# A change to a kernel

A Trainium2 kernel in Tile for eight cores. Each change is traced through the code before it is run; then its result is given, and at the end why.

## The inputs

From the reference program:

~~~python
D_MODEL = 1024
BATCH = 1
SEQ = 256
DEPTH = 1
N_BRANCH = 4
BRANCH_W = D_MODEL // 4
POOL_WINDOWS = (2, 4, 8, 16)
POOL_GROUPS = len(POOL_WINDOWS)
POOL_GW = BRANCH_W // POOL_GROUPS
SG_HEADS = 4
SG_CHUNK = 128
SG_HD = BRANCH_W // SG_HEADS
CONV_WIDTH = 31
ATT_HEADS = 4
ATT_HD = BRANCH_W // ATT_HEADS
ATT_BLOCK = 128
COL_SIZES = (
    BRANCH_W,
    2 * BRANCH_W,
    2 * BRANCH_W,
    BRANCH_W,
    BRANCH_W,
    BRANCH_W,
    ATT_HEADS,
    N_BRANCH * D_MODEL,
)
COL_TOTAL = int(sum(COL_SIZES))
COL_SPLITS = tuple(int(i) for i in np.cumsum(COL_SIZES)[:-1])
N_EXPERTS = 64
TOP_K = 6
N_GROUPS = 8
TOPK_GROUPS = 4
EXPERT_FF = 256
SHARED_FF = 256
ROUTE_SCALE = 2.5
MOE_CHUNK = 128
EPS = 1e-6
N_MOD = 6
kernel_name = "hybrid_pool_sgmlp_conformer_fox_moe_adaln"
_drawn_inputs = setup_float32
def setup_float32(seed: int = 0) -> dict:
    key = jax.random.key(0)
    ks = jax.random.split(key, 32)
    f32 = jnp.float32
    n = lambda i, shape: jax.random.normal(ks[i], shape, dtype=f32)
    L, D, E = DEPTH, D_MODEL, N_EXPERTS
    return {
        "x": n(0, (BATCH, SEQ, D)),
        "c": n(1, (BATCH, D)),
        "w_in": n(2, (L, D, COL_TOTAL)) * D ** -0.5,
        "b_f": 3.0 + 0.5 * n(3, (L, ATT_HEADS)),
        "pool_w": n(4, (L, POOL_GROUPS, POOL_GW, POOL_GW)) * POOL_GW ** -0.5,
        "pool_scale": 1.0 + 0.1 * n(5, (L, BRANCH_W)),
        "sg_ln_g": 1.0 + 0.1 * n(6, (L, BRANCH_W)),
        "sg_ln_b": 0.02 * n(7, (L, BRANCH_W)),
        "sg_w": n(8, (L, SG_HEADS, SG_CHUNK, SG_CHUNK)) * (0.5 * SG_CHUNK ** -0.5),
        "sg_b": 1.0 + 0.1 * n(9, (L, SG_HEADS, SG_CHUNK)),
        "conv_w": n(10, (L, CONV_WIDTH, BRANCH_W)) * CONV_WIDTH ** -0.5,
        "conv_b": 0.02 * n(11, (L, BRANCH_W)),
        "conv_ln_g": 1.0 + 0.1 * n(12, (L, BRANCH_W)),
        "conv_ln_b": 0.02 * n(13, (L, BRANCH_W)),
        "w_branch": n(14, (L, N_BRANCH, BRANCH_W, D)) * BRANCH_W ** -0.5,
        "w_out": n(15, (L, D, D)) * D ** -0.5,
        "mix_norm_g": 1.0 + 0.1 * n(16, (L, D)),
        "ffn_norm_g": 1.0 + 0.1 * n(17, (L, D)),
        "ada_w": n(18, (L, D, N_MOD * D)) * (0.5 * D ** -0.5),
        "ada_b": 0.02 * n(19, (L, N_MOD * D)),
        "router_w": n(20, (L, D, E)) * D ** -0.5,
        "router_bias": 0.01 * n(21, (L, E)),
        "exp_w1": n(22, (L, E, D, EXPERT_FF)) * D ** -0.5,
        "exp_w3": n(23, (L, E, D, EXPERT_FF)) * D ** -0.5,
        "exp_w2": n(24, (L, E, EXPERT_FF, D)) * EXPERT_FF ** -0.5,
        "shared_w1": n(25, (L, D, SHARED_FF)) * D ** -0.5,
        "shared_w3": n(26, (L, D, SHARED_FF)) * D ** -0.5,
        "shared_w2": n(27, (L, SHARED_FF, D)) * SHARED_FF ** -0.5,
        "final_norm_g": 1.0 + 0.1 * n(28, (D,)),
    }
def setup_float32(seed=0):
    import zlib
    import numpy as np
    out = dict(_drawn_inputs(seed))
    spreads = {}
    factors = {'sg_ln_g': 3.095, 'sg_ln_b': 26.535, 'conv_b': 3.527, 'conv_ln_b': 3.761}
    for name, (base, spread) in spreads.items():
        noise = np.random.default_rng([zlib.crc32(name.encode()), seed]).standard_normal(out[name].shape)
        drawn = base * np.exp(spread * noise) if base else spread * noise
        out[name] = __import__('jax').numpy.asarray(drawn.astype(out[name].dtype))
    for name, factor in factors.items():
        out[name] = (out[name] * factor).astype(out[name].dtype)
    return out
def setup_inputs():
    return {k: jnp.asarray(v).astype(jnp.bfloat16) for k, v in setup_float32(0).items()}
~~~

## The kernel

This version passes the check below. Parts that the changes do not touch are left out, as marked.

~~~python
from contextlib import ExitStack
import numpy as np
import ml_dtypes
import concourse.bass as bass
from concourse import mybir
A8 = ("core_a", "core_b", "hbm")
HEAD = ("core_a", "core_b")
BF = mybir.dt.bfloat16
F32 = mybir.dt.float32
ALU = mybir.AluOpType
AF = mybir.ActivationFunctionType
AX = mybir.AxisListType
EPS = 1e-6
CAP = 64
def input_shard_spec():
    return {
        "c": (None, A8),
        "ada_w": (None, A8, None),
        "sg_ln_g": (None, A8),
        "sg_ln_b": (None, A8),
        "sg_w": (None, HEAD, None, None),
        "sg_b": (None, HEAD, None),
# ... lines 23 to 34 left out
def _constants():
# ... lines 36 to 46 left out
    for g, w in enumerate((2, 4, 8, 16)):
        P = ((t[:, None] > t[None, :] - w) & (t[:, None] <= t[None, :])).astype(np.float64)
        P = P / np.minimum(t + 1, w)[None, :]
# ... lines 50 to 53 left out
def kernel(tc, ins, outs):
    nc = tc.nc
    out = outs[0]
    G = [list(range(8))]
# ... lines 58 to 62 left out
    V, S, T, P, D = nc.vector, nc.scalar, nc.tensor, nc.gpsimd, nc.sync
    stack = ExitStack()
    with tc.sbuf_pool(name="sb", bufs=1) as sb, \
            tc.tile_pool(name="ps", bufs=4, space=bass.MemoryType.PSUM) as pp:
        early = stack.enter_context(tc.sbuf_pool(name="early", bufs=1))
        cnt = [0, 0]
        def tile(shape, dt=F32, name=None):
            cnt[0] += 1
            return sb.tile(shape, dt, name=name or f"t{cnt[0]}")
        def etile(shape, dt=F32, name=None):
            cnt[0] += 1
            return early.tile(shape, dt, name=name or f"t{cnt[0]}")
        def psum(shape, dt=F32, tag=None):
            if tag is None:
                cnt[1] += 1
                tag = ("ps", "acc")[cnt[1] % 2]
            return pp.tile(shape, dt, tag=tag, name=tag)
        Wall = tile([128, 8, 6144], BF, "w_all")
        W13 = Wall[:, :, 0:4096].rearrange("p e (k m f) -> p e k m f", k=8, m=2)
        W2 = Wall[:, :, 4096:6144].rearrange("p e (k f) -> p e k f", k=2)
        room = [7 * 6144 + 6144]
        def wview(n):
            room[0] -= n
            e, o = divmod(room[0], 6144)
            if o + n > 6144:
                room[0] = (e + 1) * 6144 - n
                raise ValueError((e, o, n))
            return Wall[:, e, o:o + n]
# ... lines 91 to 97 left out
        S.dma_start(out=cact_in[:], in_=ins["c"].rearrange("a p -> p a"))
        S.activation(dummy[:], dummy[:], AF.Silu)
        x_sb = wview(2048).rearrange("p (a d) -> p a d", a=2)
        ada1 = wview(2048)
        xin = ins["x"][0].rearrange("(a p) d -> p a d", p=128)
        D.dma_start(out=x_sb[:, 0, :], in_=xin[:, 0, :])
        D.dma_start(out=x_sb[:, 1, :], in_=xin[:, 1, :])
        D.dma_start(out=ada1[:, 0:1024], in_=ins["ada_w"][0, :, 0:1024])
        D.dma_start(out=ada1[:, 1024:2048], in_=ins["ada_w"][0, :, 1024:2048])
# ... lines 107 to 112 left out
        S.dma_start(out=vrow[0:48, :], in_=ins["ada_b"][0].rearrange("(m j) -> m j", j=128))
        S.dma_start(out=vrow[48:56, :], in_=ins["mix_norm_g"][0].rearrange("(m j) -> m j", j=128))
        S.dma_start(out=vrow[56:64, :], in_=ins["ffn_norm_g"][0].rearrange("(m j) -> m j", j=128))
        S.dma_start(out=vrow[64:72, :], in_=ins["final_norm_g"].rearrange("(m j) -> m j", j=128))
        wi = ins["w_in"][0].rearrange("(k p) c -> p k c", p=128)
        wTM = wview(768).rearrange("p (k c) -> p k c", k=8)
        wT1 = etile([128, 8, 97], BF, "wT1")
        wT2 = wview(1024).rearrange("p (k c) -> p k c", k=8)
        with nc.allow_non_contiguous_dma(reason="one column"):
            D.dma_start(out=wT1[:, :, 96:97], in_=wi[:, :, bass.ds(hd + 2048, 1)])
        D.dma_start(out=wT1[:, :, 0:32], in_=wi[:, :, bass.ds(pid * 32 + 768, 32)])
        D.dma_start(out=wT1[:, :, 32:64], in_=wi[:, :, bass.ds(pid * 32 + 1024, 32)])
        D.dma_start(out=wT1[:, :, 64:96], in_=wi[:, :, bass.ds(pid * 32 + 256, 32)])
        D.dma_start(out=wTM[:, :, 0:32], in_=wi[:, :, bass.ds(pid * 32 + 512, 32)])
        D.dma_start(out=wTM[:, :, 32:64], in_=wi[:, :, bass.ds(pid * 32, 32)])
        D.dma_start(out=wTM[:, :, 64:96], in_=wi[:, :, bass.ds(pid * 32 + 1792, 32)])
        D.dma_start(out=wT2[:, :, 0:64], in_=wi[:, :, bass.ds(hd * 64 + 1280, 64)])
        D.dma_start(out=wT2[:, :, 64:128], in_=wi[:, :, bass.ds(hd * 64 + 1536, 64)])
        small = etile([32, 2], BF, "small")
        cbr = etile([1, 32], BF, "cbr")
        cwr = etile([31, 32], BF, "cwr")
        lngb = etile([128, 2, 2], BF, "lngb")
        bf_t = etile([1, 1], BF, "bf_t")
        sgw = etile([128, 128], BF, "sgw")
        sgb = etile([1, 128], BF, "sgb")
        pmat = etile([128, 384], BF, "pmat")
        pw = etile([64, 4, 64], BF, "pw")
        psc = etile([64, 4], BF, "psc")
        ident_f = etile([128, 128], F32, "ident_f")
        mhalf = tile([128, 2], F32, "mhalf")
        P.memset(mhalf[:], -0.5)
        def rsq(dst, src):
            P.tensor_tensor(dst, src, mhalf[:, 0:dst.shape[1]], ALU.pow)
        Ypad = etile([128, 292], BF, "Ypad")
        P.memset(Ypad[:], 0.0)
        zr = etile([1, 256], F32, "zr")
        P.memset(zr[:], 0.0)
        ones_f = tile([1, 128], F32, "ones_f")
        P.memset(ones_f[:], 1.0)
        cw4f = etile([128, 8], F32, "cw4f")
        P.memset(cw4f[:], 0.0)
        with nc.allow_non_contiguous_dma(reason="small vectors"):
            P.dma_start(out=sgw[:], in_=ins["sg_w"][0, 0])
            P.dma_start(out=cwr[:], in_=ins["conv_w"][0])
            P.dma_start(out=bf_t[:], in_=ins["b_f"][:, :])
            P.dma_start(out=cbr[:], in_=ins["conv_b"][:, :])
        wG = Wall[:, 5, 2048:6144].rearrange("p (k n c) -> p k n c", k=8, n=4)
        def load_gate(n):
            for k in range(0, 8, 4):
                D.dma_start(out=wG[:, k:k + 4, n, :], in_=wi[:, k:k + 4, bass.ds(pid * 128 + (2052 + 1024 * n), 128)])
        load_gate(0)
        load_gate(3)
        wb0 = etile([64, 4, 128], BF, "wb0")
        D.dma_start(out=wb0[:], in_=ins["w_branch"][0, 0].rearrange("(g c) d -> c g d", g=4))
        room[0] = 7 * 6144
        ada2 = wview(4096)
# ... lines 169 to 186 left out
        D.dma_start(out=sw2[:], in_=ins["shared_w2"][0])
        def load_pair(e0):
            for e in (e0, e0 + 1):
                for m, nm in enumerate(("exp_w1", "exp_w3")):
                    v = ins[nm][0, e].rearrange("(k p) f -> p k f", p=128)
                    for k in range(0, 8, 2):
                        D.dma_start(out=W13[:, e, k:k + 2, m, :], in_=v[:, k:k + 2])
            for h in range(2):
                for e in (e0, e0 + 1):
                    v = ins["exp_w2"][0, e].rearrange("(k p) f -> p k f", p=128)
                    for k in range(2):
                        D.dma_start(out=W2[:, e, k, 512 * h:512 * h + 512], in_=v[:, k, 512 * h:512 * h + 512])
# ... lines 199 to 215 left out
        ul_all = tile([128, 8, 130], F32, "ul_all")
        frecv = [tile([128, 8, 128], BF, f"frecv{t}") for t in range(2)]
        x3b_t = [tile([128, 130], mybir.dt.uint16, f"x3b{t}") for t in range(2)]
        x3all_t = [tile([128, 8, 130], mybir.dt.uint16, f"x3all{t}") for t in range(2)]
        x3b, x3all = [t[:].bitcast(BF) for t in x3b_t], [t[:].bitcast(BF) for t in x3all_t]
        man = ExitStack()
        shared = [e1_all, e1b_all, gv_all, *yall, mgT_all, x2all, ul_all, *frecv, *x3all_t]
        with tc.collective(replica_groups=G, shared_outs=[t[:] for t in shared], sems=15) as cc:
            def bcast(sem, o, i, **kw):
                inc = cc.remote_dma_broadcast_einops(o, i, remote_sem=cc.sems[sem], **kw)
                cc.wait_inc(cc.sems[sem], inc, acquire=[o])
            E = mybir.EngineType
            man.enter_context(tc.manual_schedule(engines={E.PE, E.Activation, E.DVE, E.Pool}))
            def warm(n, tag="acc"):
                ps = psum([128, 512], F32, tag)
                for i in range(n):
                    T.matmul(ps[:], ones_b[:], wz[:], start=True, stop=True)
            c_act = etile([128, 1], BF, "c_act")
            xss = etile([128, 2], F32, "xss")
            xn = wview(2048).rearrange("p (a d) -> p a d", a=2)
            xrs = etile([128, 2], F32, "xrs")
            S.activation(c_act[:], cact_in[:], AF.Silu)
            warm(8)
            S.activation(xn[:, 0, :], x_sb[:, 0, :], AF.Square, accum_out=xss[:, 0:1])
            V.scalar_tensor_tensor(xn[:, 1, :], x_sb[:, 1, :], 1.0, x_sb[:, 1, :], ALU.mult, ALU.mult,
                                   accum_out=xss[:, 1:2])
            V.tensor_scalar(xrs[:], xss[:], 1.0 / 1024, EPS, ALU.mult, ALU.add)
            rsq(xrs[:], xrs[:])
            e1p = psum([128, 16])
            for j in range(16):
                T.matmul(e1p[:, j:j + 1], ada1[:, 128 * j:128 * j + 128], c_act[:], start=True, stop=True)
            V.tensor_copy(e1_in[:], e1p[:])
            bcast(0, e1_all[:], e1_in[:], repeat="R p f -> S p R f")
            with nc.allow_non_contiguous_dma(reason="small vectors"):
                P.dma_start(out=sgb[:], in_=ins["sg_b"][0])
                P.dma_start(out=small[:, 0:1], in_=ins["sg_ln_g"].rearrange("a p -> p a"))
                P.dma_start(out=small[:, 1:2], in_=ins["sg_ln_b"].rearrange("a p -> p a"))
                P.dma_start(out=pmat[:], in_=pm_d[bass.ds(hd, 1), :, :].rearrange("a p f -> (a p) f"))
            with nc.allow_non_contiguous_dma(reason="small vectors"):
                P.dma_start(out=lngb[:, 0, :], in_=ins["conv_ln_g"][0].rearrange("(j q) -> q j", j=2))
                P.dma_start(out=lngb[:, 1, :], in_=ins["conv_ln_b"][0].rearrange("(j q) -> q j", j=2))
                P.dma_start(out=pw[:], in_=ins["pool_w"][0].rearrange("g c d -> c g d"))
                P.dma_start(out=psc[:], in_=ins["pool_scale"][0].rearrange("(g c) -> c g", g=4))
            for t in range(2):
                V.tensor_scalar(xn[:, t, :], x_sb[:, t, :], xrs[:, t:t + 1], None, ALU.mult)
            P.tensor_copy(ident_f[:], ident)
            vps = psum([128, 72], BF, "ps")
            T.transpose(vps[:], vrow[:], ident[0:72, 0:72])
            vcol = tile([128, 72], F32, "vcol")
            S.activation(vcol[:], vps[:], AF.Copy)
            xT = []
            for g in range(2):
                xT.append(psum([128, 4, 256], BF, "acc"))
            for t in range(2):
                for k in range(8):
                    T.transpose(xT[k // 4][:, k % 4, 128 * t:128 * t + 128], xn[:, t, 128 * k:128 * k + 128], ident)
            xo = tile([128, 2, 128], BF, "xo")
            V.tensor_copy(xo[:], x_sb[:, :, bass.ds(pid * 128, 128)])
            xop = psum([128, 256], BF, "ps")
            for t in range(2):
                T.transpose(xop[:, 128 * t:128 * t + 128], xo[:, t, :], ident)
            warm(3)
            m1 = etile([128, 16], F32, "m1")
            V.tensor_reduce(m1[:], e1_all[:].rearrange("p r f -> p f r"), AX.X, ALU.add)
            V.tensor_tensor(m1[:], m1[:], vcol[:, 0:16], ALU.add)
            A1 = etile([128, 8], F32, "A1")
            V.scalar_tensor_tensor(A1[:], m1[:, 8:16], 1.0, vcol[:, 48:56], ALU.add, ALU.mult)
            hT = [etile([128, 256], BF, f"hT{k}") for k in range(8)]
            for k in range(8):
                kk = (k % 2) * 4 + k // 2
                src = xT[kk // 4][:, kk % 4, :]
                if k % 2 == 0:
                    V.tensor_scalar(hT[kk][:], src, A1[:, kk:kk + 1], m1[:, kk:kk + 1], ALU.mult, ALU.add)
                else:
                    S.activation(hT[kk][:], src, AF.Identity, bias=m1[:, kk:kk + 1], scale=A1[:, kk:kk + 1])
            xTo = tile([128, 256], F32, "xTo")
            V.tensor_copy(xTo[:], xop[:])
            p1 = psum([128, 256], F32, "acc")
            tm = psum([128, 2, 96], F32, "ps")
            p2 = psum([128, 256], F32, "ps")
# ... lines 296 to 321 left out
            tg = etile([32, 256], F32, "tg")
            S.activation(tg[:], p1[32:64, :], AF.Tanh, scale=0.5)
            V.scalar_tensor_tensor(Ypad[96:128, 32:288], tg[:], 1.0, p1[0:32, :], ALU.add, ALU.mult)
            for jj in range(3):
                lag = 3 - jj
                V.tensor_copy(Ypad[32 * jj:32 * jj + 32, 32 + lag:288 + lag], Ypad[96:128, 32:288])
            fa = etile([1, 256], F32, "fa")
            S.activation(fa[:], p1[96:97, :], AF.Softplus, bias=bff[:], scale=-1.0)
            upl = etile([128, 2, 32], BF, "upl")
            vat = etile([128, 2, 32], BF, "vat")
# ... lines 332 to 337 left out
            ncum = etile([1, 256], F32, "ncum")
            co = psum([128, 2, 32], F32, "acc")
            for t in range(2):
                for i in range(8):
                    off = 32 - 4 * (7 - i) + 128 * t
                    T.matmul(co[:, t, :], Ypad[:, off:off + 128], sd[:, i, :], start=(i == 0), stop=False)
                T.matmul(co[:, t, :], ones_b[0:1, :], cbr[:], start=False, stop=True)
            V.tensor_scalar(qT[:], p2[0:64, :], 0.125, None, ALU.mult)
            V.tensor_copy(kT[:], p2[64:128, :])
# ... lines 347 to 354 left out
            warm(3)
            sp = psum([128, 128], F32, "acc")
            T.matmul(sp[:], qT[:, 0:128], kT[:, 0:128], start=True, stop=False)
            T.matmul(sp[:], ident, negm, start=False, stop=False)
            T.matmul(sp[:], ones_f[:], ncum[:, 0:128], start=False, stop=True)
            sp2 = psum([128, 256], F32, "acc")
            T.matmul(sp2[:], qT[:, 128:256], kT[:], start=True, stop=False)
            T.matmul(sp2[:, 128:256], ident, negm, start=False, stop=False)
            T.matmul(sp2[:], ones_f[:], ncum[:], start=False, stop=True)
            V.tensor_copy(upl[:], tm[:, :, 32:64])
            V.tensor_copy(vat[:], tm[:, :, 64:96])
# ... lines 366 to 368 left out
            sm = etile([128, 2], F32, "sm")
            V.tensor_reduce(mx[:, 0:1], sp[:], AX.X, ALU.max, negate=True)
            smf = etile([32, 2], F32, "smf")
            rs_sb = etile([32, 128], F32, "rs_sb")
            V.tensor_copy(smf[:], small[:])
            V.tensor_copy(rs_sb[:], r2[:])
            V.tensor_reduce(mx[:, 1:2], sp2[:], AX.X, ALU.max, negate=True)
            V.scalar_tensor_tensor(rs_sb[:], r1[:], smf[:, 1:2], rs_sb[:], ALU.mult, ALU.add)
            S.activation(pr[:, 0:128], sp[:], AF.Exp, bias=mx[:, 0:1], accum_out=sm[:, 0:1])
            S.activation(pr[:, 128:384], sp2[:], AF.Exp, bias=mx[:, 1:2], accum_out=sm[:, 1:2])
            S.activation(dummy[:], dummy[:], AF.Silu)
            po = psum([128, 256], F32, "ps")
            T.matmul(po[0:32, :], upl[:, 0, :], pmat[:, 0:256], start=True, stop=False)
            T.matmul(po[0:32, 128:256], upl[:, 1, :], pmat[:, 256:384], start=False, stop=True)
            wb0s = etile([64, 4, 128], BF, "wb0s")
            pwT = etile([64, 4, 64], BF, "pwT")
            P.tensor_tensor(wb0s[:], wb0[:], psc[:].unsqueeze(2).to_broadcast([64, 4, 128]), ALU.mult)
            pps = psum([64, 4, 64], BF, "ps")
            for g in range(4):
                T.transpose(pps[:, g, :], pw[:, g, :], ident[0:64, 0:64])
            def gate_mm(n):
                ps = psum([128, 256], F32, "ps")
                for k in range(8):
                    T.matmul(ps[:], wG[:, k, n, :], hT[k][:], start=(k == 0), stop=(k == 7))
                return ps
            tgt = {}
            def gate_act(n, ps):
                tgt[n] = etile([128, 256], BF, f"tgt{n}")
                S.activation(tgt[n][:], ps[:], AF.Tanh, scale=0.5)
            gp0 = gate_mm(0)
            S.activation(pwT[:], pps[:], AF.Copy)
            gate_act(0, gp0)
            V.reciprocal(sm[:], sm[:])
            V.tensor_scalar(prb[:, 0:128], pr[:, 0:128], sm[:, 0:1], None, ALU.mult)
            V.tensor_scalar(prb[:, 128:384], pr[:, 128:384], sm[:, 1:2], None, ALU.mult)
            sag = etile([128, 2, 2], F32, "sag")
            srs = etile([128, 2], F32, "srs")
            sst = etile([128, 2, 6], F32, "sst")
            cag = etile([128, 2, 2], F32, "cag")
            crs = etile([128, 2], F32, "crs")
            yn = etile([128, 2, 256], BF, "yn")
            cst_ = etile([128, 2, 6], F32, "cstat")
            tp = psum([128, 384], BF, "acc")
            for i in range(3):
                T.transpose(tp[:, 128 * i:128 * i + 128], prb[:, 128 * i:128 * i + 128], ident)
            gp3 = gate_mm(3)
            gate_act(3, gp3)
            for t in range(2):
                V.bn_stats(sst[:, t, :], gv_all[:, :, t, :])
            pT = etile([128, 384], BF, "pT")
            V.tensor_copy(pT[:], tp[:])
            V.tensor_copy(ysrc[0][:], po[0:32, :])
            bcast(2, yall[0][:], ysrc[0][:], repeat="R (p j) f -> S (R p) j f", sizes={"j": 2})
            for t in range(2):
                V.bn_aggr(sag[:, t, :], sst[:, t, :])
            V.tensor_scalar(srs[:], sag[:, :, 1], EPS, None, ALU.add)
            rsq(srs[:], srs[:])
            ao = psum([128, 256], F32, "acc")
            T.matmul(ao[0:32, :], vat[:, 0, :], pT[:, 0:256], start=True, stop=False)
            T.matmul(ao[0:32, 128:256], vat[:, 1, :], pT[:, 256:384], start=False, stop=True)
            for t in range(2):
                V.bn_stats(cst_[:, t, :], yall[2][:, :, t, :])
            V.tensor_copy(ysrc[3][:], ao[0:32, :])
            bcast(4, yall[3][:], ysrc[3][:], repeat="R (p j) f -> S (R p) j f", sizes={"j": 2})
            for t in range(2):
                V.bn_aggr(cag[:, t, :], cst_[:, t, :])
            V.tensor_scalar(crs[:], cag[:, :, 1], EPS, None, ALU.add)
            vh = etile([128, 2, 32], BF, "vh")
            for t in range(2):
                V.tensor_scalar(vh[:, t, :], gvs[:, t, :], sag[:, t, 0:1], srs[:, t:t + 1], ALU.subtract, ALU.mult)
            rsq(crs[:], crs[:])
            e2p = psum([128, 32], F32, "ps")
            for j in range(32):
                T.matmul(e2p[:, j:j + 1], ada2[:, 128 * j:128 * j + 128], c_act[:], start=True, stop=True)
            gp1 = gate_mm(1)
            so = psum([32, 256], F32, "acc")
            for t in range(2):
                T.matmul(so[:, 128 * t:128 * t + 128], vh[:, t, :], wsT[:], start=True, stop=True)
            S.activation(e1b_in[:], e2p[:], AF.Copy)
            bcast(5, e1b_all[:], e1b_in[:], repeat="R p f -> S p R f")
            gate_act(1, gp1)
            st_sb = etile([32, 2, 128], F32, "st_sb")
            V.scalar_tensor_tensor(st_sb[:], so[:].rearrange("c (t s) -> c t s", t=2), smf[:, 0:1],
                                   rs_sb[:].unsqueeze(1).to_broadcast([32, 2, 128]), ALU.mult, ALU.add)
            V.tensor_tensor(ysrc[1][:], st_sb[:].rearrange("c t s -> c (t s)"), ug[:], ALU.mult)
            bcast(3, yall[1][:], ysrc[1][:], repeat="R (p j) f -> S (R p) j f", sizes={"j": 2})
            fps = psum([128, 2, 128], F32, "ps")
            for g in range(4):
                for j in range(2):
                    T.matmul(fps[32 * g:32 * g + 32, j, :], pwT[:, g, j::2], wb0s[:, g, :], start=True, stop=True)
            wbf = etile([128, 2, 128], BF, "wbf")
            S.activation(wbf[:], fps[:], AF.Copy)
            gate_act(2, gate_mm(2))
            for t in range(2):
                V.tensor_scalar(yn[:, t, :].rearrange("p (r c) -> p r c", r=8), yall[2][:, :, t, :], cag[:, t, 0:1],
                                crs[:, t:t + 1], ALU.subtract, ALU.mult)
            lnf = etile([128, 2, 2], F32, "lnf")
            V.tensor_copy(lnf[:], lngb[:])
            prod = {}
            def branch(n):
                bp = psum([128, 256], F32, "acc")
                for j in range(2):
                    w = wbf[:, j, :] if n == 0 else wb[:, n - 1, j, :]
                    y = yln if n == 2 else yall[n]
                    T.matmul(bp[:], w, y[:, j, :], start=(j == 0), stop=(j == 1))
                prod[n] = etile([128, 256], F32, f"prod{n}")
                V.scalar_tensor_tensor(prod[n][:], tgt[n][:], 1.0, bp[:], ALU.add, ALU.mult)
            branch(0)
            branch(3)
            ynp = psum([128, 2, 256], BF, "acc")
            yln = etile([128, 2, 256], BF, "yln")
            for j in range(2):
                for t in range(2):
                    T.transpose(ynp[:, j, 128 * t:128 * t + 128], yn[:, t, 128 * j:128 * j + 128], ident)
            for j in range(2):
                S.activation(yln[:, j, :], ynp[:, j, :], AF.Silu, scale=lnf[:, 0, j:j + 1], bias=lnf[:, 1, j:j + 1])
            V.tensor_tensor(prod[0][:], prod[0][:], prod[3][:], ALU.add)
            branch(1)
            V.tensor_tensor(prod[0][:], prod[0][:], prod[1][:], ALU.add)
            branch(2)
            V.tensor_tensor(mgT[:], prod[0][:], prod[2][:], ALU.add)
            bcast(6, mgT_all[:].rearrange("q j f -> q (j f)") if False else mgT_all[:], mgT[:],
                  repeat="R (p j) f -> S (R p) j f", sizes={"j": 8})
            m2 = tile([128, 4, 8], F32, "m2")
            V.tensor_reduce(m2[:].rearrange("p a b -> p (a b)"), e1b_all[:].rearrange("p r f -> p f r"), AX.X, ALU.add)
            V.tensor_tensor(m2[:].rearrange("p a b -> p (a b)"), m2[:].rearrange("p a b -> p (a b)"), vcol[:, 16:48], ALU.add)
            A2 = tile([128, 8], F32, "A2")
# ... lines 496 to 505 left out
            GMF = tile([128, 3, 128], F32, "GMF")
# ... lines 507 to 509 left out
            wos = tile([128, 8, 128], BF, "wos")
            P.tensor_tensor(wos[:, 5:8], wo[:, 5:8], GMF[:, 0, :].unsqueeze(1).to_broadcast([128, 3, 128]), ALU.mult)
            V.tensor_tensor(wos[:, 0:5], wo[:, 0:5], GMF[:, 0, :].unsqueeze(1).to_broadcast([128, 5, 128]), ALU.mult)
            V.tensor_copy(own[:, 2:3], A2[:, bass.ds(pid, 1)])
            rwA = tile([128, 64], F32, "rwA")
            V.tensor_scalar(rwA[:], rw[:, bass.ds(pid, 1), :].rearrange("p a e -> p (a e)"), own[:, 2:3], None, ALU.mult)
            onef = tile([128, 1], F32, "onef")
            V.memset(onef[:], 1.0)
            rb5 = tile([128, 64], F32, "rb5")
            V.tensor_scalar(rb5[:], rbias[:], 0.5, None, ALU.add)
            warm(4)
            mtp = psum([128, 256], F32, "acc")
            for k in range(8):
                T.matmul(mtp[:], wos[:, k, :], mgT_all[:, k, :], start=(k == 0), stop=(k == 7))
            mxp = psum([128, 256], F32, "acc")
            def mx_mm(t):
                for k in range(8):
                    T.matmul(mxp[:, 128 * t:128 * t + 128], mgT_all[:, k, 128 * t:128 * t + 128], wos[:, k, :],
                             start=(k == 0), stop=(k == 7))
            mx_mm(0)
            x2T = tile([128, 256], F32, "x2T")
            V.tensor_tensor(x2T[:], mtp[:], xTo[:], ALU.add)
            xqT = tile([128, 256], F32, "xqT")
            S.activation(xqT[:], x2T[:], AF.Square)
            up = psum([128, 2, 65], F32, "ps")
            for t in range(2):
                T.matmul(up[:, t, 0:64], x2T[:, 128 * t:128 * t + 128], rwA[:], start=True, stop=True)
            for t in range(2):
                T.matmul(up[:, t, 64:65], xqT[:, 128 * t:128 * t + 128], onef[:], start=True, stop=True)
            V.tensor_copy(ul[:], up[:])
            bcast(8, ul_all[:], ul[:].rearrange("p t e -> p (t e)"), repeat="R p f -> S p R f")
            mx_mm(1)
            x2s = tile([128, 2, 128], F32, "x2s")
            V.tensor_tensor(x2s[:].rearrange("p a d -> p (a d)"), mxp[:], xo[:].rearrange("p a d -> p (a d)"), ALU.add)
            V.tensor_copy(x2b[:], x2s[:])
            bcast(7, x2all[:], x2b[:], repeat="R p t f -> S p R t f")
            xq = tile([128, 128], F32, "xq")
            c0p = psum([128, 64], F32, "ps")
            for k in range(8):
                T.matmul(c0p[:], B2[:, k:k + 1].to_broadcast([128, 128]), rwf[:, k, :], start=(k == 0), stop=(k == 7))
            c0 = tile([128, 64], F32, "c0")
            V.tensor_copy(c0[:], c0p[:])
            warm(6)
            us = tile([128, 2, 65], F32, "us")
            rs2 = tile([128, 2], F32, "rs2")
            ulv = ul_all[:].rearrange("p r (t e) -> p t e r", t=2)
            V.tensor_reduce(rs2[:], ulv[:, :, 64, :], AX.X, ALU.add)
            V.tensor_scalar(rs2[:], rs2[:], 1.0 / 1024, EPS, ALU.mult, ALU.add)
            rsq(rs2[:], rs2[:])
            dg = tile([128, 2, 128], BF, "dg")
            for t in range(2):
                P.tensor_scalar(dg[:, t], ident, rs2[:, t:t + 1], None, ALU.mult)
            V.tensor_reduce(us[:, :, 0:64], ulv[:, :, 0:64, :], AX.X, ALU.add)
            sc = tile([128, 2, 64], F32, "sc")
            for t in range(2):
                V.scalar_tensor_tensor(sc[:, t, :], us[:, t, 0:64], rs2[:, t:t + 1], c0[:], ALU.mult, ALU.add)
            S.activation(sc[:], sc[:], AF.Tanh, scale=0.5)
            x2n = tile([128, 2, 8, 128], BF, "x2n")
            P.tensor_scalar(x2n[:, 0], x2all[:, :, 0, :], rs2[:, 0:1], None, ALU.mult)
            warm(8)
            h2T = [tile([128, 256], BF, f"h2T{k}") for k in range(8)]
            def h2_part(ks):
                for k in ks:
                    ps = psum([128, 256], F32, "ps")
                    for t in range(2):
                        T.matmul(ps[:, 128 * t:128 * t + 128], x2all[:, k, t, :], dg[:, t], start=True, stop=True)
                    S.activation(h2T[k][:], ps[:], AF.Identity, bias=B2[:, k:k + 1], scale=A2[:, k:k + 1])
                    warm(1)
            h2_part(range(8))
            sel = tile([128, 2, 64], F32, "sel")
            V.scalar_tensor_tensor(sel[:], sc[:], 0.5, rb5[:].unsqueeze(1).to_broadcast([128, 2, 64]), ALU.mult, ALU.add)
            selg = sel[:].rearrange("p t (g e) -> p (t g) e", e=8)
# ... lines 582 to 612 left out
            T.matmul(pps[:, 0:8], tri_s, emb[:, 0, :], start=True, stop=True)
            T.matmul(pps[:, 8:16], ones_b[:], emb[:, 0, :], start=True, stop=False)
            T.matmul(pps[:, 8:16], tri_s, emb[:, 1, :], start=False, stop=True)
            T.matmul(pps[:, 16:24], ones_b[:], emb[:, 0, :], start=True, stop=False)
            T.matmul(pps[:, 16:24], ones_b[:], emb[:, 1, :], start=False, stop=True)
            cntf = tile([128, 8], F32, "cntf")
            S.activation(x2n[:, 1], x2all[:, :, 1, :], AF.Copy, scale=rs2[:, 1:2])
            warm(1)
            wsc = tile([128, 2, 64], F32, "wsc")
# ... lines 622 to 631 left out
            fsend = [late.tile([128, 8, 128], BF, name=f"fsend{t}") for t in range(2)]
            def build(n):
                S01 = late.tile([128, 2, n, CAP], BF, name=f"S01_{n}", tag=f"S01_{n}")
                for t in range(2):
                    V.tensor_tensor(S01[:, t], iota.unsqueeze(1).to_broadcast([128, n, CAP]),
                                    posm[:, t, :].unsqueeze(2).to_broadcast([128, n, CAP]), ALU.is_equal)
                return S01
            def selt(S01, n):
                SelG = late.tile([128, 2, n, CAP], BF, name=f"SelG_{n}", tag=f"SelG_{n}")
                SelT = late.tile([128, n // 2, 256], BF, name=f"SelT_{n}", tag=f"SelT_{n}")
                for t in range(2):
                    P.tensor_tensor(SelG[:, t], S01[:, t], gto[:, t, :].unsqueeze(2).to_broadcast([128, n, CAP]), ALU.mult)
                ps = psum([128, n // 2, 256], BF, "ps")
                for t in range(2):
                    for q in range(n // 2):
                        T.transpose(ps[:, q, 128 * t:128 * t + 128],
                                    SelG[:, t, 2 * q:2 * q + 2, :].rearrange("p e c -> p (e c)"), ident)
                V.tensor_copy(SelT[:], ps[:])
                return SelT
            def gather(Sel, n):
                X = []
                for k in range(8):
# ... lines 654 to 656 left out
                    xk = late.tile([128, n * CAP], BF, name=f"X{k}_{n}", tag=f"X{k}_{n}")
                    if k % 2 == 0:
                        V.tensor_scalar(xk[:], ps[:], A2[:, k:k + 1], B2[:, k:k + 1], ALU.mult, ALU.add)
                    else:
                        S.activation(xk[:], ps[:], AF.Identity, bias=B2[:, k:k + 1], scale=A2[:, k:k + 1])
                    X.append(xk)
                return X
            def ffn(q, X, parts=((0, 1),), between=None):
                ab = psum([128, 2, 2, 2, CAP], F32, "ps")
                th = wk.tile([128, 2, 128], F32, tag="th", name="th")
                hid = wk.tile([128, 2, 2, CAP], BF, tag="hid", name="hid")
# ... lines 668 to 681 left out
                return hid
            def down_h(q, hid, yb, h, split=False):
                o = 512 * h
                if split:
# ... lines 686 to 703 left out
            def down(q, hid):
                yb = wk.tile([128, 1024], BF, tag="yb", name="yb")
                for h in range(2):
                    down_h(q, hid, yb, h)
                return yb
            def combine(yb, ST, acc, last=False, order=((0, 0), (1, 0), (0, 1), (1, 1))):
                for t, h in order:
                    T.matmul(acc[t][h][:], ST[:, 128 * t:128 * t + 128], yb[:, 512 * h:512 * h + 512],
                             start=False, stop=last)
            S01 = build(8)
            sa = psum([128, 256], F32, "ps")
# ... lines 715 to 722 left out
            X = gather(S01, 8)
            for t in range(2):
                V.tensor_scalar(em[:, t, :], msel[:, t, :], etop[:, t, 5:6], None, ALU.is_ge)
            for t in range(2):
                V.scalar_tensor_tensor(wsc[:, t, :], sc[:, t, :], 1.0, em[:, t, :], ALU.add, ALU.mult,
                                       accum_out=wsum[:, t:t + 1])
            V.reciprocal(wsum[:], wsum[:])
            gto = tile([128, 2, 8], F32, "gto")
            for t in range(2):
                V.tensor_scalar(gto[:, t, :], wsc[:, t, bass.ds(pid * 8, 8)], wsum[:, t:t + 1], 2.5, ALU.mult, ALU.mult)
            hid0 = ffn(0, X)
            acc = [[psum([128, 512], F32, "acc") for _ in range(2)] for _ in range(2)]
            for t in range(2):
                for h in range(2):
                    T.matmul(acc[t][h][:], shb[:, 128 * t:128 * t + 128], sw2[:, 512 * h:512 * h + 512], start=True, stop=False)
            SelT = selt(S01, 8)
            hid1 = ffn(1, X)
            y0 = down(0, hid0)
            hid2 = ffn(2, X)
            combine(y0, SelT[:, 0], acc)
            y1 = down(1, hid1)
            uc = tile([128, 24], F32, "uc")
# ... lines 745 to 760 left out
            un = tile([128, 2], F32, "un")
            V.tensor_scalar(ub[:], us_[:], 0.5, None, ALU.is_ge, ALU.add, accum_out=un[:, 0:1])
            V.scalar_tensor_tensor(ub[:], us_[:], -9.0, ua[:], ALU.add, ALU.subtract)
            V.tensor_scalar(ub[:], ub[:], 0.0, None, ALU.max)
# ... lines 765 to 767 left out
            y2 = []
            def mid():
                combine(y1, SelT[:, 1], acc)
                y2.append(down(2, hid2))
            hid3 = ffn(3, X, parts=((0,), (1,)), between=mid)
            combine(y2[0], SelT[:, 2], acc)
            y3 = wk.tile([128, 1024], BF, tag="yb", name="yb")
            down_h(3, hid3, y3, 0, split=True)
            down_h(3, hid3, y3, 1, split=True)
            def unit(i):
                e = nc.values_load(cmi[0:1, bass.ds(i, 1)], engines=(E.PE, E.DVE), min_val=0, max_val=7)
                pc = late.tile([128, 2], F32, name="pc", tag="pc")
                V.tensor_scalar(pc[:].unsqueeze(2), posm[:, :, bass.ds(e, 1)], r64[:, bass.ds(i, 1)], None, ALU.subtract)
                Su, Gu = (late.tile([128, 2, CAP], BF, name=n, tag=n) for n in ("Su", "Gu"))
                for t in range(2):
                    V.tensor_scalar(Su[:, t], iota, pc[:, t:t + 1], None, ALU.is_equal)
                for t in range(2):
                    V.tensor_scalar(Gu[:, t], Su[:, t], gto[:, t, bass.ds(e, 1)], None, ALU.mult)
                Xu = late.tile([128, 8, CAP], BF, name="Xu", tag="Xu")
                for g in range(2):
                    ps = psum([128, 4, CAP], F32, "ps")
                    for kk in range(4):
                        for t in range(2):
                            T.matmul(ps[:, kk, :], x2n[:, t, 4 * g + kk, :], Su[:, t], start=(t == 0), stop=(t == 1))
                    for kk in range(4):
                        k = 4 * g + kk
                        if g == 0:
                            V.tensor_scalar(Xu[:, k, :], ps[:, kk, :], A2[:, k:k + 1], B2[:, k:k + 1], ALU.mult, ALU.add)
                        else:
                            S.activation(Xu[:, k, :], ps[:, kk, :], AF.Identity, bias=B2[:, k:k + 1], scale=A2[:, k:k + 1])
                pst = psum([64, 256], BF, "ps")
                for t in range(2):
                    T.transpose(pst[:, 128 * t:128 * t + 128], Gu[:, t, :], ident)
                STu = late.tile([64, 256], BF, name="STu", tag="STu")
                V.tensor_copy(STu[:], pst[:])
                ab = psum([64, 2, 256], F32, "ps")
                for k in range(8):
                    T.matmul(ab[:].rearrange("p m f -> p (m f)"), Xu[:, k, :],
                             W13[:, bass.ds(e, 1), k].rearrange("p a m f -> p (a m f)"), start=(k == 0), stop=(k == 7))
                thu = late.tile([64, 256], F32, name="thu", tag="thu")
                hb = late.tile([64, 256], BF, name="hb", tag="hb")
                S.activation(thu[:], ab[:, 0, :], AF.Silu)
                V.tensor_tensor(hb[:], thu[:], ab[:, 1, :], ALU.mult)
                hps = psum([128, 2, CAP], BF, "ps")
                for f in range(2):
                    T.transpose(hps[:, f, :], hb[:, 128 * f:128 * f + 128], ident[0:64, 0:64])
                hu = late.tile([128, 2, CAP], BF, name="hu", tag="hu")
                V.tensor_copy(hu[:], hps[:])
                yu = late.tile([64, 1024], BF, name="yu", tag="yu")
                for h in range(2):
                    yp = psum([64, 512], F32, "ps")
                    for f in range(2):
                        T.matmul(yp[:], hu[:, f, :], W2[:, bass.ds(e, 1), f, 512 * h:512 * h + 512].rearrange("p a f -> p (a f)"),
                                 start=(f == 0), stop=(f == 1))
                    if h == 0:
                        V.tensor_copy(yu[:, 0:512], yp[:])
                    else:
                        S.activation(yu[:, 512:1024], yp[:], AF.Copy)
                combine(yu, STu, acc)
            man.close()
            nu = nc.values_load(cmi[0:1, 24:25], min_val=0, max_val=24)
            with tc.If(nu > 0):
                unit(0)
                with tc.If(nu > 1):
                    with tc.For_i(1, nu, 1) as i:
                        unit(i)
            man.enter_context(tc.manual_schedule(engines={E.PE, E.Activation, E.DVE, E.Pool}))
            combine(y3, SelT[:, 3], acc, last=True, order=((0, 0), (1, 0), (0, 1), (1, 1)))
            def fview(t, h):
                return fsend[t][:, 4 * h:4 * h + 4, :]
            def evac(t, h, eng):
                a = acc[t][h][:].rearrange("p (r d) -> p r d", r=4)
                if eng is V:
                    V.tensor_copy(fview(t, h), a)
                else:
                    S.activation(fview(t, h), a, AF.Copy)
            evac(0, 0, V)
            evac(1, 0, S)
            warm(8, "ps")
            evac(0, 1, V)
            evac(1, 1, S)
            for t in range(2):
                bcast(9 + t, frecv[t][:], fsend[t][:], rearrange="R p S f -> S p R f")
            x3 = tile([128, 2, 128], F32, "x3")
            rs3 = tile([128, 2], F32, "rs3")
            fos = []
            for t in range(2):
                fo = psum([128, 128], F32, "ps")
                for r in range(8):
                    T.matmul(fo[:], ident, frecv[t][:, r, :], start=(r == 0), stop=(r == 7))
                fos.append(fo)
            for t in range(2):
                V.tensor_tensor(x3[:, t, :], fos[t][:], GMF[:, 1, :], ALU.mult)
                V.tensor_tensor(x3[:, t, :], x3[:, t, :], x2s[:, t, :], ALU.add)
                S.activation(xq[:], x3[:, t, :], AF.Square, accum_out=x3b[t][:, 128:130].bitcast(F32))
                P.tensor_tensor(x3b[t][:, 0:128], x3[:, t, :], GMF[:, 2, :], ALU.mult)
                bcast(11 + t, x3all_t[t][:], x3b_t[t][:], repeat="R p f -> S p R f")
            o = [late.tile([128, 8, 128], BF, name=f"o{t}") for t in range(2)]
            def ss3(t):
                V.tensor_reduce(rs3[:, t:t + 1], x3all[t][:, :, 128:130].bitcast(F32).rearrange("p r f -> p f r"), AX.X, ALU.add)
                V.tensor_scalar(rs3[:, t:t + 1], rs3[:, t:t + 1], 1.0 / 1024, EPS, ALU.mult, ALU.add)
                rsq(rs3[:, t:t + 1], rs3[:, t:t + 1])
            def store(t):
                for h in range(2):
                    ov, iv = o[t][:, 4 * h:4 * h + 4], x3all[t][:, 4 * h:4 * h + 4, 0:128]
                    V.tensor_scalar(ov, iv, rs3[:, t:t + 1], None, ALU.mult)
                    (D, S)[h].dma_start(out=out[0, 128 * t:128 * t + 128, 512 * h:512 * h + 512],
                                        in_=ov.rearrange("p r d -> p (r d)"))
            ss3(0)
            ss3(1)
            store(0)
            store(1)
            man.close()
        stack.close()
~~~

## The check

Each version is built for the chip and then run in the instruction-level simulator with its race detector on. The run must end, and the outputs must be finite and agree with the reference within bounds. A version can fail by a data race, a semaphore race, a deadlock, NaN or inf, wrong values, a read of memory that it has not written, or a refusal by the build. The simulator fills memory that was never written with NaN and refuses most reads of bytes that still belong to an earlier tile. Tile gives a tile its slot at its first write; tiles of one tag take their slots in the order in which the code first writes them, while other ready work may be reordered; a deadlock over slots is found when the kernel is built. The race detector takes semaphore waits and drains, with what follows from them, as order. Queue order serves between TensorE's matmuls and transposes, except in the row-tile case below; on another engine it does not order a compute instruction's write after an earlier compute instruction's read, whatever the distance. It also counts as data races, when nothing orders them, two engines on one PSUM bank and 32-partition quadrant, reads included; two matmuls from different row tiles of one tiling mode into one bank and quadrant; and two Pool instructions in which different Q7 cores both read or both write the same 16 partitions, the cores being counted from each operand's start partition. A wait on an engine's compute instruction covers its earlier compute instructions. Most reads of SBUF or PSUM bytes last written under another tensor's name are refused, padding included.

## Change 1, to the kernel above

~~~diff
--- before.py
+++ after.py
@@ -139,10 +139,8 @@
         pw = etile([64, 4, 64], BF, "pw")
         psc = etile([64, 4], BF, "psc")
         ident_f = etile([128, 128], F32, "ident_f")
-        mhalf = tile([128, 2], F32, "mhalf")
-        P.memset(mhalf[:], -0.5)
         def rsq(dst, src):
-            P.tensor_tensor(dst, src, mhalf[:, 0:dst.shape[1]], ALU.pow)
+            P.tensor_scalar(dst, src, EPS, -0.5, ALU.add, ALU.pow)
         Ypad = etile([128, 292], BF, "Ypad")
         P.memset(Ypad[:], 0.0)
         zr = etile([1, 256], F32, "zr")
@@ -236,11 +234,10 @@
             xrs = etile([128, 2], F32, "xrs")
             S.activation(c_act[:], cact_in[:], AF.Silu)
             warm(8)
-            S.activation(xn[:, 0, :], x_sb[:, 0, :], AF.Square, accum_out=xss[:, 0:1])
-            V.scalar_tensor_tensor(xn[:, 1, :], x_sb[:, 1, :], 1.0, x_sb[:, 1, :], ALU.mult, ALU.mult,
+            S.activation(xn[:, 0, :], x_sb[:, 0, :], AF.Square, scale=1.0 / 32, accum_out=xss[:, 0:1])
+            V.scalar_tensor_tensor(xn[:, 1, :], x_sb[:, 1, :], 1.0 / 1024, x_sb[:, 1, :], ALU.mult, ALU.mult,
                                    accum_out=xss[:, 1:2])
-            V.tensor_scalar(xrs[:], xss[:], 1.0 / 1024, EPS, ALU.mult, ALU.add)
-            rsq(xrs[:], xrs[:])
+            rsq(xrs[:], xss[:])
             e1p = psum([128, 16])
             for j in range(16):
                 T.matmul(e1p[:, j:j + 1], ada1[:, 128 * j:128 * j + 128], c_act[:], start=True, stop=True)
@@ -421,8 +418,7 @@
             bcast(2, yall[0][:], ysrc[0][:], repeat="R (p j) f -> S (R p) j f", sizes={"j": 2})
             for t in range(2):
                 V.bn_aggr(sag[:, t, :], sst[:, t, :])
-            V.tensor_scalar(srs[:], sag[:, :, 1], EPS, None, ALU.add)
-            rsq(srs[:], srs[:])
+            rsq(srs[:], sag[:, :, 1])
             ao = psum([128, 256], F32, "acc")
             T.matmul(ao[0:32, :], vat[:, 0, :], pT[:, 0:256], start=True, stop=False)
             T.matmul(ao[0:32, 128:256], vat[:, 1, :], pT[:, 256:384], start=False, stop=True)
@@ -432,11 +428,10 @@
             bcast(4, yall[3][:], ysrc[3][:], repeat="R (p j) f -> S (R p) j f", sizes={"j": 2})
             for t in range(2):
                 V.bn_aggr(cag[:, t, :], cst_[:, t, :])
-            V.tensor_scalar(crs[:], cag[:, :, 1], EPS, None, ALU.add)
             vh = etile([128, 2, 32], BF, "vh")
             for t in range(2):
                 V.tensor_scalar(vh[:, t, :], gvs[:, t, :], sag[:, t, 0:1], srs[:, t:t + 1], ALU.subtract, ALU.mult)
-            rsq(crs[:], crs[:])
+            rsq(crs[:], cag[:, :, 1])
             e2p = psum([128, 32], F32, "ps")
             for j in range(32):
                 T.matmul(e2p[:, j:j + 1], ada2[:, 128 * j:128 * j + 128], c_act[:], start=True, stop=True)
@@ -530,7 +525,7 @@
             x2T = tile([128, 256], F32, "x2T")
             V.tensor_tensor(x2T[:], mtp[:], xTo[:], ALU.add)
             xqT = tile([128, 256], F32, "xqT")
-            S.activation(xqT[:], x2T[:], AF.Square)
+            S.activation(xqT[:], x2T[:], AF.Square, scale=1.0 / 32)
             up = psum([128, 2, 65], F32, "ps")
             for t in range(2):
                 T.matmul(up[:, t, 0:64], x2T[:, 128 * t:128 * t + 128], rwA[:], start=True, stop=True)
@@ -554,7 +549,6 @@
             rs2 = tile([128, 2], F32, "rs2")
             ulv = ul_all[:].rearrange("p r (t e) -> p t e r", t=2)
             V.tensor_reduce(rs2[:], ulv[:, :, 64, :], AX.X, ALU.add)
-            V.tensor_scalar(rs2[:], rs2[:], 1.0 / 1024, EPS, ALU.mult, ALU.add)
             rsq(rs2[:], rs2[:])
             dg = tile([128, 2, 128], BF, "dg")
             for t in range(2):
@@ -832,7 +826,7 @@
                     with tc.For_i(1, nu, 1) as i:
                         unit(i)
             man.enter_context(tc.manual_schedule(engines={E.PE, E.Activation, E.DVE, E.Pool}))
-            combine(y3, SelT[:, 3], acc, last=True, order=((0, 0), (1, 0), (0, 1), (1, 1)))
+            combine(y3, SelT[:, 3], acc, last=True, order=((0, 0), (0, 1), (1, 0), (1, 1)))
             def fview(t, h):
                 return fsend[t][:, 4 * h:4 * h + 4, :]
             def evac(t, h, eng):
@@ -841,11 +835,10 @@
                     V.tensor_copy(fview(t, h), a)
                 else:
                     S.activation(fview(t, h), a, AF.Copy)
-            evac(0, 0, V)
-            evac(1, 0, S)
             warm(8, "ps")
-            evac(0, 1, V)
-            evac(1, 1, S)
+            for t in range(2):
+                evac(t, 0, V)
+                evac(t, 1, S)
             for t in range(2):
                 bcast(9 + t, frecv[t][:], fsend[t][:], rearrange="R p S f -> S p R f")
             x3 = tile([128, 2, 128], F32, "x3")
@@ -859,13 +852,12 @@
             for t in range(2):
                 V.tensor_tensor(x3[:, t, :], fos[t][:], GMF[:, 1, :], ALU.mult)
                 V.tensor_tensor(x3[:, t, :], x3[:, t, :], x2s[:, t, :], ALU.add)
-                S.activation(xq[:], x3[:, t, :], AF.Square, accum_out=x3b[t][:, 128:130].bitcast(F32))
+                S.activation(xq[:], x3[:, t, :], AF.Square, scale=1.0 / 32, accum_out=x3b[t][:, 128:130].bitcast(F32))
                 P.tensor_tensor(x3b[t][:, 0:128], x3[:, t, :], GMF[:, 2, :], ALU.mult)
                 bcast(11 + t, x3all_t[t][:], x3b_t[t][:], repeat="R p f -> S p R f")
             o = [late.tile([128, 8, 128], BF, name=f"o{t}") for t in range(2)]
             def ss3(t):
                 V.tensor_reduce(rs3[:, t:t + 1], x3all[t][:, :, 128:130].bitcast(F32).rearrange("p r f -> p f r"), AX.X, ALU.add)
-                V.tensor_scalar(rs3[:, t:t + 1], rs3[:, t:t + 1], 1.0 / 1024, EPS, ALU.mult, ALU.add)
                 rsq(rs3[:, t:t + 1], rs3[:, t:t + 1])
             def store(t):
                 for h in range(2):
~~~

### Trace

1. The hunks, in the diff's order.
 - `rsq`: the `mhalf` tile (8 bytes per partition) and its memset go. The Pool op becomes `P.tensor_scalar(dst, src, EPS, -0.5, ALU.add, ALU.pow)`.
 - First norm: `scale=1.0 / 32` on the Square, factor `1.0 / 1024` in the DVE op, the DVE scale/eps op removed, `rsq(xrs[:], xss[:])`.
 - `srs`: the DVE eps op removed, Pool reads `sag[:, :, 1]`.
 - `crs`: the same with `cag[:, :, 1]`.
 - `xqT`: `scale=1.0 / 32`.
 - `rs2`: the DVE scale/eps op removed.
 - Last combine: order becomes (0,0),(0,1),(1,0),(1,1).
 - Evacuation: `warm(8, "ps")` moves ahead of all four; V takes h=0 and S takes h=1 for each t.
 - `x3b` sum: `scale=1.0 / 32`.
 - `ss3`: the DVE scale/eps op removed.

2. Operand legality of the new `rsq`. Sources are `xss`, `sag`, `cag`, `rs2`, `rs3`. `xss`, `sag` and `cag` come from `etile`, `rs2` and `rs3` from `tile`, all of them SBUF pools, so the Trainium skill's PSUM page, which bars GpSimd from PSUM, is not met. Both scalars are immediates. The argument order matches other calls in the file: `V.tensor_scalar(xrs[:], xss[:], 1.0 / 1024, EPS, ALU.mult, ALU.add)` has scalar1, scalar2, op0, op1. So the result is (src + EPS) to the power -0.5. Pow on Pool is already present in the removed tensor_tensor form, and Pool tensor_scalar in the `dg` line; the Trainium skill does not say whether pow is legal as a second op there. No printed line contradicts it. All means and variances are at least 0, so the base is at least about 1e-6 and no NaN arises.

3. Who else used `mhalf`? The printed lines name it in the tile, the memset and `rsq` only. Left-out lines cannot be checked. Nothing printed after the change names it, so nothing printed reads an unwritten tile.

4. First norm values. Square of x/32 is x²/1024 exactly up to rounding, since 1/32 is a power of two. Summed over 1024 elements, `xss[:, 0:1]` is the mean square. The DVE form is (x · 1/1024) · x, accumulated in `xss[:, 1:2]`: also the mean square. Then + EPS and pow -0.5 give the old `xrs`. The accumulator outputs stay F32. The bf16 values written into `xn` as a by-product are overwritten by `V.tensor_scalar(xn[:, t, :], x_sb[:, t, :], xrs[:, t:t + 1], ...)` before the transposes read them. Equal result.

5. First norm ordering. Does removing the DVE op lose an order? It was the point at which DVE waited for ACT's `xss` column. Now Pool reads both columns, one written by ACT and one by DVE, and needs a wait on each; these are tracked tile accesses, for which Tile makes the waits. Then DVE writes `xn[:, 0, :]`, first written by ACT's Square. That DVE op reads `xrs`, so it waits for Pool, which waited for ACT's instruction. The order ACT → Pool → DVE survives. For `xn[:, 1, :]` the earlier writer is DVE itself, and the same chain through `xss[:, 1:2]` and Pool orders the two writes. The suspicion closes on the `xrs[:, t:t + 1]` operand.

6. `srs` and `crs`. `sag[:, :, 1]` is [128, 2], step 2 floats, starting at partition 0, and `srs` is [128, 2]: shapes agree. The sources are written by the `bn_aggr` pair just above in DVE order. Pool reads them, and DVE later reads `sag[:, t, 0:1]` for `vh`; nobody rewrites `sag`. Queue positions: DVE bn_aggr(sag), Pool rsq(srs), DVE bn_aggr(cag), DVE vh waits for srs, Pool rsq(crs) waits for cag. Every wait points backward in code order, so no cycle. `crs` is now first written by Pool, and its reader, the `yn` op, comes later. All these Pool operands begin at partition 0 with 128 partitions, so core k takes the same 16 partitions in each; the different-cores rule does not bite.

7. `rs2`. `xqT` now holds x²/1024; column 64 of `up` is its product with `onef`, a partial mean over 128 channels. The copy to `ul` and the broadcast carry it, and `V.tensor_reduce(rs2[:], ulv[:, :, 64, :], ...)` adds 8 cores: mean square. Pool then adds EPS in place. Columns 0 to 63 use `x2T`, not `xqT`, so logits keep their scale. Readers `dg`, `sc`, `x2n` follow `rsq`. In-place Pool use waits for the DVE reduce. Values equal.

8. Last combine. The four `acc` tiles are [128, 512] F32, 2048 bytes, one bank each; tag `acc` has 4 slots and all are held. Each tile gets one final `start=False, stop=True` matmul in either order, so sums do not change. The weights `ST[:, 128*t...]` and columns of `yb` follow (t, h) inside the loop. No group shares a bank, so the order of groups cannot disturb written-bits.

9. Evacuation, run by hand. t=0: V copies acc[0][0] to `fsend[0][:, 0:4, :]`, S copies acc[0][1] to `fsend[0][:, 4:8, :]`. t=1: V acc[1][0], S acc[1][1], likewise. All 16 blocks of the two tiles are written exactly once. Can two engines meet on one bank? V on acc[0][0], S on acc[0][1], PE finishing acc[1][0] or acc[1][1], warm in a `ps` bank: four different banks. Each evacuation waits for its own tile's last matmul. The PSUM page of the Trainium skill makes collisions a matter of bank and quadrant, so this closes.

10. Two writers of one `fsend` tile. Their byte ranges are disjoint: 1024 bytes each of 2048. Does `bcast(9 + t)` wait for both? It reads `fsend[t][:]`, the whole tile, so it depends on V and S. `x3b_t[t]` already has two producers (ACT for the sum, Pool for the 128 columns) before its broadcast, and a broadcast of that form needs nothing special. No semaphore number changes.

11. `warm(8, "ps")` earlier. In code order it takes its `ps` slot after the units and before the two `fo` tiles, exactly where it did among the `ps` tiles, because the evacuations allocate no PSUM. On PE it still follows combine. Its slot waits only for earlier `ps` readers, none of which come after it. No cycle over slots; it reads `ones_b` and `wz`, as the earlier warms do.

12. Final norm. The ACT accumulator writes F32 into `x3b[t][:, 128:130].bitcast(F32)`, now sum of x²/1024 over 128 channels; the 8-core reduce gives the mean; `rsq` adds EPS. Columns 0 to 127 come from `x3` times GMF, unscaled. `ss3(0)` and `ss3(1)` touch different columns of `rs3`, and `store` reads each after Pool. Scratch `xq` is written twice by ACT as earlier and not read here.

13. Weighing. No printed line shows a fault: each 1/1024 is applied once, each EPS once, and every moved access has a tracked dependency. The riskiest new access is the broadcast of `fsend[t]` with two producing engines, closed by its read of the whole tile at `bcast(9 + t, frecv[t][:], fsend[t][:], ...)`. What remains open is a left-out use of `mhalf` and the legality of immediate pow on Pool. The forecast is a pass.

Verdict before the run: it passes the check (chance of passing: 88 in 100).

### Result

The version was refused by the build.

~~~text
AssertionError: tensor_scalar on nc.gpsimd: op0=add and op1=pow must each be one of bypass, add, subtract, mult, max, min, is_equal, is_gt, is_ge, is_le, is_lt, the Pool engine's TENSOR_SCALAR op set (neuron-cc: NCC_IXCG966 "Instruction engine check failed (Pool)"; a bit-vector op pair is a Vector-engine-only form there, NCC_IBIR766). not_equal and the bit-vector ops run on nc.vector.tensor_scalar; divide, pow, mod and abs_max on neither engine's tensor_scalar
~~~

## Trying a fix

The message refuses a `tensor_scalar` on `nc.gpsimd` with op0=add and op1=pow: add is in the Pool set that it lists, pow is not, and it says that neither engine's `tensor_scalar` takes pow. The only printed op of that form is the new line in `rsq`, `P.tensor_scalar(dst, src, EPS, -0.5, ALU.add, ALU.pow)`; its first call is `rsq(xrs[:], xss[:])`. Step 2 left this open and inferred too much from the old `tensor_tensor` pow. A repair can add EPS with a legal scalar op and take pow in the tensor form with `mhalf`, which the kernel before the change built and ran. Both belong inside `rsq`, on Pool: one edit mends all five uses, and the DVE scale/eps ops stay removed.

~~~diff
--- before.py
+++ after.py
@@ -140,6 +140,9 @@
         psc = etile([64, 4], BF, "psc")
         ident_f = etile([128, 128], F32, "ident_f")
+        mhalf = tile([128, 2], F32, "mhalf")
+        P.memset(mhalf[:], -0.5)
         def rsq(dst, src):
-            P.tensor_scalar(dst, src, EPS, -0.5, ALU.add, ALU.pow)
+            P.tensor_scalar(dst, src, EPS, None, ALU.add)
+            P.tensor_tensor(dst, dst, mhalf[:, 0:dst.shape[1]], ALU.pow)
         Ypad = etile([128, 292], BF, "Ypad")
         P.memset(Ypad[:], 0.0)
~~~

Add alone is in the listed set, and the tensor pow passed before. The value is still (src + EPS) to the power -0.5. The second Pool op reads `dst`, so Tile makes it wait for the first; both start at partition 0, so each core keeps its partitions. `mhalf` takes back its 8 bytes per partition, which fitted before. The main risk is a fault in the reordered evacuation or the two-producer broadcast, which the refused build had hidden; the trace's steps 8 to 11 speak against one. Chance of passing: 90 in 100.

The patched version passed the check.

The pass confirms that add in a Pool `tensor_scalar` and pow in a Pool `tensor_tensor` both build, and that the reordered evacuation hid no second fault for the check; the patched version was not run on a chip. The patch cures the fault. It gives up the single Pool instruction and the removal of `mhalf`. EPS could also be added on DVE before each `rsq`, at the price of that part of the change.

## Why change 1 failed

The deciding rule comes from the build: what an engine accepts is fixed per instruction, so an op that Pool takes between two tensors need not be open to it with scalar operands. Before the change, `P.tensor_tensor(dst, src, mhalf[:, 0:dst.shape[1]], ALU.pow)` kept to the tensor form, and EPS came from a DVE `tensor_scalar` whose ops were mult and add, or add alone.

On a chip. The build refuses this version, so no program exists and nothing reaches a chip.

The trace in hindsight. Step 2 went wrong. It wrote that "Pow on Pool is already present in the removed tensor_tensor form, and Pool tensor_scalar in the `dg` line", then closed with "No printed line contradicts it". That joined two proofs about different things: pow was shown for `tensor_tensor`, and `tensor_scalar` on Pool only with mult. The passing code pointed the other way: it kept a tile `mhalf` filled with -0.5, an odd expense if an immediate exponent were allowed. That was a warning and not proof; the op set itself appears only in the message. Step 13 listed immediate pow on Pool as open, yet still forecast a pass at 88.

The arithmetic of steps 4, 7 and 12 holds, and so do steps 8 to 11 on the evacuation: the patched version keeps those lines and passes.

To carry over. When a change moves an ALU op to another instruction or engine, as here from `tensor_tensor` to `tensor_scalar` on Pool, check that op against the op set of the new instruction on that engine. An operand tile that holds only a constant suggests the immediate form may have been refused.
